# A change to a kernel

A Trainium2 kernel in raw Bass. Each change is traced through the code before it is run; then its result is given, and at the end why.

## The inputs

From the reference program:

~~~python
D_MODEL = 1024
BATCH = 1
SEQ = 256
DEPTH = 1
DEC_BATCH = 8
DEC_SEQ = 8
PAST_LEN = 2048
PAGE_SIZE = 128
MIX_WIDTH = D_MODEL
POOL_WIDTH = MIX_WIDTH // 2
POOL_WINDOWS = (2, 4, 8, 16)
POOL_GROUPS = len(POOL_WINDOWS)
POOL_GROUP_DIM = POOL_WIDTH // POOL_GROUPS
POOL_MAX = max(POOL_WINDOWS)
DN_WIDTH = MIX_WIDTH - POOL_WIDTH
DN_HEAD_DIM = 128
DN_HEADS = DN_WIDTH // DN_HEAD_DIM
CONV_W = 4
DN_CHUNK = 64
IN_WIDTH = POOL_WIDTH + 4 * DN_WIDTH + 2 * DN_HEADS
N_EXPERTS = 32
TOP_K = 4
D_FF = D_MODEL
SWIGLU_LIMIT = 7.0
SWIGLU_ALPHA = 1.702
MOE_BLOCK = 128
PLE_DIM = 256
NORM_EPS = 1e-6
kernel_name = "hybrid_pool_gdn_moe_ple_step"
~~~

The reference program's inputs, by name, type and shape:

~~~text
x_prompt: float32 [1, 256, 1024]
x_sample: float32 [8, 8, 1024]
state_pool: float32 [1, 8, 15, 512]
state_conv: float32 [1, 8, 3, 1536]
state_ssm: float32 [1, 8, 4, 128, 128]
p_prompt: float32 [1, 1, 256, 256]
p_sample: float32 [1, 8, 8, 256]
ln_mix: float32 [1, 1024]
w_in: float32 [1, 1024, 2568]
pool_w: float32 [1, 4, 128, 128]
pool_scale: float32 [1, 512]
conv_w: float32 [1, 4, 1536]
a_log: float32 [1, 4]
dt_bias: float32 [1, 4]
dn_norm: float32 [1, 128]
w_out: float32 [1, 1024, 1024]
ln_moe: float32 [1, 1024]
router_w: float32 [1, 1024, 32]
router_b: float32 [1, 32]
w_gate: float32 [1, 32, 1024, 1024]
b_gate: float32 [1, 32, 1024]
w_up: float32 [1, 32, 1024, 1024]
b_up: float32 [1, 32, 1024]
w_down: float32 [1, 32, 1024, 1024]
b_down: float32 [1, 32, 1024]
ln_ple: float32 [1, 1024]
w_ple_gate: float32 [1, 1024, 1024]
w_ple: float32 [1, 256, 1024]
final_norm: float32 [1024]
~~~

## The kernel

This version passes the check below. Parts that the changes do not touch are left out, as marked.

~~~python
from contextlib import ExitStack
import concourse.bass as bass
from concourse import mybir
F32 = mybir.dt.float32
I32 = mybir.dt.int32
ALU = mybir.AluOpType
ACT = mybir.ActivationFunctionType
AX_X = mybir.AxisListType.X
P = 128
D_MODEL = 1024
KT = D_MODEL // P
SEQ = 256
DB, DS = 8, 8
NSAMP = DB * DS
T = SEQ + NSAMP
TILES = [(0, P), (P, P), (SEQ, NSAMP)]
NT = len(TILES)
POOL_W = 512
WINDOWS = (2, 4, 8, 16)
PG = len(WINDOWS)
PH = max(WINDOWS) - 1
HEADS = 4
CONV = 4
CH = CONV - 1
QKV_T = 3 * HEADS
IN_W = POOL_W + 4 * HEADS * P + 2 * HEADS
NB_IN = 5
E = 32
TOPK = 4
FF = 1024
LIMIT = 7.0
ALPHA = 1.702
PLE = 256
EPS = 1e-6
CAP = 64
PAIRS = E // 2
EPAD = E + 2
RING = 8
SLOT = 4096
CPM = 4
CPP = 3 * CPM
NCH = PAIRS * CPP
UEW = (PH + SEQ) + DB * (PH + DS)
# ... lines 44 to 49 stand in the diff
def chain(eng, own):
    counts = {}
    def step(ins, s=None, value=None):
        s = own if s is None else s
        counts[s.name] = counts.get(s.name, 0) + 1
        ins.then_inc(s, 1)
        eng.wait_ge(s, counts[s.name] if value is None else value)
    return step
def trunk_kernel(nc, d, o):
    with ExitStack() as ctx:
        def sb(name, shape, dt=F32):
            return ctx.enter_context(nc.sbuf_tensor(name, shape, dt))
        def sem(name):
            return ctx.enter_context(nc.semaphore(name))
        ring = sb("ring", [P, RING, SLOT])
        X = sb("x_resid", [P, NT * D_MODEL])
        H = sb("h_region", [P, QKV_T * T])
        HT = sb("ht_region", [P, KT * T])
        Q = sb("q_region", [P, QKV_T * QEW])
        U = sb("u_region", [P, PG * UEW])
        Z = sb("z_region", [P, 2 * D_MODEL])
        ident = sb("ident", [P, P])
        ones = sb("ones", [P, P])
        causal = sb("causal", [P, P])
# ... lines 74 to 79 stand in the diff
        wrout = sb("wrout", [P, KT, E])
# ... lines 81 to 88 stand in the diff
        PS = ctx.enter_context(nc.psum_tensor("ps", [P, 8, 512], F32))
        x3 = X[:, :].rearrange("p (t d) -> p t d", t=NT)
        h3 = H[:, 0:NT * D_MODEL].rearrange("p (t d) -> p t d", t=NT)
# ... lines 92 to 150 left out
        st_conv = ring[0:DB * CH, 7, 0:QKV_T * P]
        st_pool = ring[0:DB * PH, 7, 1536:2048]
        vrows = ring[0:77, 7, 2048:2176]
# ... lines 154 to 169 stand in the diff
        Lg, gtm, eqm, cum, sel, exq = (rt(i) for i in range(6))
        m8 = Q[:, 1700:1724].rearrange("p (t e) -> p t e", t=NT)
        ngt = Q[:, 1724:1727]
        den = Q[:, 1727:1730]
        cnt = Q[:, 1730:1762]
        flg = Q[:, 1762:1826].rearrange("p (e b) -> p e b", b=2)
# ... lines 176 to 183 stand in the diff
        wpg = ring[:, 6:8, :].rearrange("p s (k f) -> p (s k) f", k=4)
        sg3 = Q[:, 0:3072].rearrange("p (t f) -> p t f", t=NT)
        fnb = U[:, 0:1024]
# ... lines 187 to 195 left out
        bias_in = sem("bias_in")
        chunk_in = [sem(f"chunk_in{c}") for c in range(2 * CPP)]
        ovch_in = [sem(f"ovch_in{c}") for c in range(OV_CHUNKS)]
        wpg_in = sem("wpg_in")
        tail_in = sem("tail_in")
        out_done = sem("out_done")
        chunk_used = sem("chunk_used")
        ov_used = sem("ov_used")
        win_used = sem("win_used")
        filled = [sem(f"filled{b}") for b in range(8)]
        drained = [sem(f"drained{b}") for b in range(8)]
# ... lines 207 to 215 left out
        a_step = sem("a_step")
        g_step = sem("g_step")
        v_mark = sem("v_mark")
# ... lines 219 to 225 stand in the diff
            + ["ss2", "exq", "ss3"] + [f"ss4{t}" for t in range(NT)])}
        g_ready = sem("g_ready")
        small_zero = sem("small_zero")
# ... lines 229 to 238 left out
        v_ov = sem("v_ov")
        pair_sel = sem("pair_sel")
# ... lines 241 to 244 left out
        ovy_act = sem("ovy_act")
        hid_act = sem("hid_act")
        ov_sel = sem("ov_sel")
        ovg_act = sem("ovg_act")
        ovs_act = sem("ovs_act")
        ovh_act = sem("ovh_act")
# ... lines 251 to 255 left out
        def nxt(name, banks=range(8)):
            banks = list(banks)
            use(name, banks[rr[0] % len(banks)])
            rr[0] += 1
# ... lines 260 to 279 left out
        for s in range(1, LEVELS):
            ts = [t for t in range(NT) if t < 2 or s < 3]
# ... lines 282 to 294 left out
        for t in range(NT):
            for hf in range(2):
                nxt(f"op{t}{hf}")
# ... lines 298 to 308 stand in the diff
        for n in (["pT0", "pT1"] + [f"tT{t}{hf}" for t in range(NT) for hf in range(2)]
                  + [f"{w}{t}{hf}" for t in range(NT) for hf in range(2) for w in ("pg", "pp")]):
            nxt(n, range(6))
        def bank(name):
            return PS[:, uses[name][0], :]
        def can_fill(eng, name):
            b, k = uses[name]
            if k:
                eng.wait_ge(drained[b], k)
        def is_filled(eng, name):
            b, k = uses[name]
            eng.wait_ge(filled[b], k + 1)
        def is_drained(eng, name):
            b, k = uses[name]
            eng.wait_ge(drained[b], k + 1)
        def fsem(name):
            return filled[uses[name][0]]
# ... lines 326 to 337 left out
        def ov_chunk(e, c):
            w = chunk_src["gud"[c // 2]][bass.ds(e, 1)]
            r = (c % 2) * 4 * P
            return w[:, r:r + 4 * P, :].rearrange("a (k p) f -> p (a k) f", p=P)
        block = ctx.enter_context(nc.Block())
        @block.sync
        def _(sp):
# ... lines 345 to 378 left out
                         d["w_out"][0, 512:1024].rearrange("(k p) f -> p k f", p=P)).then_inc(wout_in, 16)
            for t in range(NT):
                is_drained(sp, f"oT{t}")
# ... lines 382 to 392 stand in the diff
                    is_filled(sp, "op21")
                else:
                    sp.wait_ge(s0_stored, 16)
                load_chunk(sp, c, 0, chunk_in[c])
            with sp.Fori(0, PAIRS // 2 - 1) as i:
                for c in range(2 * CPP):
                    cc = (c + RING) % (2 * CPP)
                    e = i * 4 + 4 * ((c + RING) // (2 * CPP)) + 2 * (cc // CPP)
                    sp.wait_ge(chunk_used, i * (2 * CPP) + c + 1)
                    load_chunk(sp, cc, e, chunk_in[cc])
            last = (PAIRS // 2 - 1) * 2 * CPP
            for c in range(2 * CPP - RING):
# ... lines 405 to 422 stand in the diff
                sp.dma_start(pin[0:n, t, :], src).then_inc(tail_in, 16)
            sp.dma_start(wple, d["w_ple"][0].rearrange("(k p) f -> p k f", p=P)).then_inc(tail_in, 16)
            sp.dma_start(fnb, d["final_norm"].rearrange("(a f) -> a f", a=1).broadcast_to([P, D_MODEL])
                         ).then_inc(tail_in, 16)
            for t, (t0, n) in enumerate(TILES):
                sp.wait_ge(v_mark, VM[f"yout{t}"])
# ... lines 429 to 434 left out
        def _(pool):
# ... lines 436 to 462 left out
            for s in range(1, LEVELS):
# ... lines 464 to 466 left out
                step(g.memset(vs, 1.0))
                step(g.affine_select(out=vs, in_=vs, compare_op=ALU.is_ge, fill=0.0, base=-z,
# ... lines 469 to 474 stand in the diff
            is_drained(pool, "sc")
            for c in [4, 5, 6, 7, 0, 1, 2, 3, 8, 9, 10, 11]:
                is_drained(pool, f"pr{c + 4}")
                step(g.tensor_copy(clast[:, c, :].rearrange("p (b r) -> p b r", b=DB),
                                   sample_cols(qe, c, CH, DS, CH)), packed)
            is_drained(pool, "sp")
            for c in range(PG):
                is_drained(pool, f"pr{c}")
# ... lines 483 to 502 left out
        def _(act):
# ... lines 504 to 510 left out
            def copy(out, in_, name):
                is_filled(act, name)
                step(a.activation(out, in_, ACT.Copy), dsem(name), uses[name][1] + 1)
# ... lines 514 to 530 left out
                step(ins, dsem("sp") if c == PG - 1 else None, uses["sp"][1] + 1)
# ... lines 532 to 596 left out
            act.wait_ge(v_mark, VM["S2"])
            act.dma_start(o[4][0, 0].rearrange("h d e -> d h e"), S1).then_inc(ssm_stored, 16)
            act.wait_ge(v_mark, VM["S0"])
            act.dma_start(o[7][0].rearrange("b h d e -> d b h e"), s0).then_inc(s0_stored, 16)
            act.wait_ge(v_mark, VM["x2"])
# ... lines 602 to 604 left out
            root(rstd[:, :])
            is_filled(act, "lg")
# ... lines 607 to 613 stand in the diff
            NSTEP = 8
            with act.Fori(0, PAIRS // 2) as i:
                for half in range(2):
                    n0 = [0]
                    def lstep(ins, s, v):
                        ins.then_inc(s, 1)
                        act.wait_ge(s, v)
                    def aux(k, out, in_):
                        l = 13 * half + k
                        b, m = 6 + l % 2, l // 2
                        act.wait_ge(filled[b], base[b] + 1 + m + i * 13)
                        lstep(a.activation(out, in_, ACT.Copy), drained[b], base[b] + 1 + m + i * 13)
                    act.wait_ge(g_act, i * 2 + half + 2)
# ... lines 627 to 631 left out
                    aux(10, SgT[1 - half][:, :, :],
                        PS[:, 6 + (13 * half + 10) % 2, 0:384].rearrange("p (t s) -> p t s", t=NT))
                    act.wait_ge(chunk_used, i * (2 * CPP) + (half + 1) * CPP)
                    lstep(a.activation(ybuf, PS[:, 4:6, :].rearrange("p b f -> p (b f)"), ACT.Copy),
# ... lines 636 to 659 stand in the diff
                     a_mark if t == NT - 1 else None, AM["ss3"] if t == NT - 1 else None)
            root(rstd[:, :])
            copy(pT[:, 0, :], bank("pT0")[:, 0:T], "pT0")
            copy(pT[:, 1, :], bank("pT1")[:, 0:T], "pT1")
            for t, (t0, n) in enumerate(TILES):
                for hf in range(2):
                    nm = f"pg{t}{hf}"
                    is_filled(act, nm)
                    step(a.activation(sg3[0:n, t, hf * 512:(hf + 1) * 512], bank(nm)[0:n, :], ACT.Sigmoid),
                         dsem(nm), uses[nm][1] + 1)
# ... lines 670 to 675 left out
        def _(pe):
            mm = nc.tensor.matmul
            seen = [0] * 8
            def fill(name):
                b, k = uses[name]
                assert k == seen[b], (name, k, seen[b])
                seen[b] += 1
                can_fill(pe, name)
                return PS[:, b, :]
            def tr(out, in_):
                n = in_.shape[0]
                return nc.tensor.transpose(out, in_, ident[0:n, 0:n])
# ... lines 688 to 698 left out
            last.then_inc(fsem("sp"), 1)
            def transposes(prefix):
                for t, (t0, n) in enumerate(TILES):
                    for hf in range(2):
                        ps = fill(f"{prefix}{t}{hf}")
                        for k in range(4):
                            c0 = (hf * 4 + k) * P
# ... lines 706 to 852 left out
            for h in range(HEADS):
                pe.wait_ge(v_mark, VM[f"vm{h}"])
                for q in range(2):
                    nm = f"ns{h}{'ab'[q]}"
# ... lines 857 to 881 left out
            last.then_inc(fsem("lg"), 1)
            is_drained(pe, "lg")
# ... lines 884 to 886 left out
            last.then_inc(fsem("lgT"), 1)
            pe.wait_ge(v_mark, VM["sel"])
            ps = fill("rk")
            for t in range(NT):
                for u in range(t):
                    mm(ps[:, t * E:(t + 1) * E], ones[:, :], sel[:, u, :], start=(u == 0), stop=False)
                mm(ps[:, t * E:(t + 1) * E], strict[:, :], sel[:, t, :], start=(t == 0), stop=True)
# ... lines 894 to 904 stand in the diff
                    for t in range(NT):
                        last = mm(ps, Ssel[:, t, :], h3[:, t, hf * 512:(hf + 1) * 512], start=(t == 0), stop=(t == NT - 1))
                    last.then_inc(sm_, 1)
            def turn(k0, fills, src):
                for hf in range(2):
                    ps, sm_ = fills(k0 + hf)
                    for k in range(4):
# ... lines 912 to 923 stand in the diff
            is_drained(pe, "g0a"), is_drained(pe, "g0b")
            turn(2, lambda k: (fill(names[k]), fsem(names[k])), xg)
# ... lines 926 to 928 left out
            last.then_inc(fsem("sgt0"), 1)
            is_drained(pe, "xt0b")
            is_drained(pe, "xt0a"), is_drained(pe, "sgt0")
# ... lines 932 to 934 left out
            with pe.Fori(0, PAIRS // 2) as i:
                for half in range(2):
                    pair = i * 2 + half
                    def aux(k):
                        l = 13 * half + k
                        b, m = 6 + l % 2, l // 2
# ... lines 941 to 950 stand in the diff
                            for kk in range(2):
                                k = (c - c0) * 2 + kk
                                for hf in range(2):
# ... lines 954 to 960 stand in the diff
                    pe.wait_ge(drained[6], base[6] + i * 13 + 7 * half)
                    pe.wait_ge(drained[7], base[7] + i * 13 + 6 * half)
                    pe.wait_ge(g_act, pair + 1)
                    product(0, 0, xgT, 0)
                    pe.wait_ge(up_act, pair + 1)
                    product(CPM, 2, xgT, 1)
# ... lines 967 to 972 stand in the diff
                            mm(ps[0:n, :], SgT[1 - half][:, t, 0:n], ybuf[:, hf * 512:(hf + 1) * 512],
                               start=True, stop=True).then_inc(sm_, 1)
                    pe.wait_ge(hid_act, pair + 1)
                    turn(8, aux, ubuf)
                    ps, sm_ = aux(10)
                    for t in range(NT):
# ... lines 979 to 985 stand in the diff
                    for hf in range(2):
                        ps, sm_ = fillb(t * 2 + hf)
                        mm(ps[0:n, :], sg[:, t, 0:n], ybuf[:, hf * 512:(hf + 1) * 512], start=True, stop=True
                           ).then_inc(sm_, 1)
            def last_bank(k):
                b, m = 6 + k % 2, k // 2
                pe.wait_ge(drained[b], base[b] + 13 * (PAIRS // 2) + m)
                return PS[:, b, :], filled[b]
# ... lines 994 to 1040 stand in the diff
                for t, (t0, n) in enumerate(TILES):
                    last = tr(ps[:, t0:t0 + n], pin[0:n, t, k * P:(k + 1) * P])
                last.then_inc(fsem(f"pT{k}"), 1)
            pe.wait_ge(v_mark, VM["h3"])
            transposes("tT")
            for t in range(NT):
                for hf in range(2):
                    is_drained(pe, f"tT{t}{hf}")
            pe.wait_ge(wpg_in, 16)
            is_drained(pe, "pT0"), is_drained(pe, "pT1")
# ... lines 1051 to 1062 left out
        def _(dve):
# ... lines 1064 to 1067 left out
            def mark(ins, name):
                marked[0] += 1
                assert VM[name] == marked[0], (name, VM[name], marked[0])
                ins.then_inc(v_mark, 1)
                dve.wait_ge(v_mark, marked[0])
            def drain(ins, name):
                step(ins, dsem(name), uses[name][1] + 1)
# ... lines 1075 to 1237 left out
            mark(v.tensor_tensor(S1, S1, ps4("S2", P, P), ALU.add), "S2")
            drain(v.tensor_copy(oss[:, 0:1], bank("S2")[:, 0:1]), "S2")
# ... lines 1240 to 1277 left out
            for t, (t0, n) in enumerate(TILES):
                ins = v.tensor_scalar(h3[0:n, t, :], x3[0:n, t, :], rstd[0:n, t:t + 1], None, ALU.mult)
# ... lines 1280 to 1283 left out
            for t, (t0, n) in enumerate(TILES):
                ins = v.tensor_copy(Lg[0:n, t, :], bank("lgT")[0:n, t * E:(t + 1) * E])
# ... lines 1286 to 1288 left out
            mark(v.tensor_tensor(exq[:, :, :], Lg[:, :, :], m8[:, :, 0:1].broadcast_to([P, NT, E]), ALU.subtract), "m8")
# ... lines 1290 to 1313 left out
            drain(v.tensor_copy(cnt, bank("rk")[:, NT * E:(NT + 1) * E]), "rk")
            def select(out_sem, value, half, rank_pair, gate_pair, experts):
                io = iotaf[:, 0:CAP].unsqueeze(1).unsqueeze(1).broadcast_to([P, NT, 2, CAP])
                sv = Ssel.rearrange("p t (a s) -> p t a s", a=2)
                gv = Sgat.rearrange("p t (a s) -> p t a s", a=2)
                rv = rank_pair.rearrange("p a t -> p t a").unsqueeze(3).broadcast_to([P, NT, 2, CAP])
# ... lines 1320 to 1336 stand in the diff
                return (xgT[:, k0:k0 + 4, :], name.rearrange("p (k s) -> p k s", k=4), w, ALU.mult)
# ... lines 1338 to 1343 stand in the diff
                step(v.tensor_copy(evec[:, :, bi], iotaf[:, 0:E]))
            flat = flg.rearrange("p e b -> p (e b)")
            step(v.tensor_tensor_scan(pos, ones[:, 0:2 * E], flat, 0.0, ALU.mult, ALU.add))
            step(v.tensor_tensor(evec, evec, flg, ALU.mult))
# ... lines 1348 to 1357 stand in the diff
            is_filled(dve, "sgt0")
            with dve.Fori(0, PAIRS // 2) as i:
                VPP = 3 + 2
                for half in range(2):
                    pair = i * 2 + half
                    cnt_ = [0]
                    def lstep(ins):
                        cnt_[0] += 1
                        k = half * VPP + cnt_[0]
                        ins.then_inc(v_loop, 1)
                        dve.wait_ge(v_loop, i * (2 * VPP) + k)
                    def lmark(ins, s, value):
                        ins.then_inc(s, 1)
                        dve.wait_ge(s, value)
                    def aux(k, op, *args):
                        l = 13 * half + k
                        b, m = 6 + l % 2, l // 2
                        dve.wait_ge(filled[b], base[b] + 1 + m + i * 13)
                        lmark(op(*args), drained[b], base[b] + 1 + m + i * 13)
                    def auxbank(k):
# ... lines 1378 to 1389 stand in the diff
                    lstep(v.scalar_tensor_tensor(out=ubuf, in0=ubuf, scalar=1.0, in1=gbuf, op0=ALU.add, op1=ALU.mult))
                    dve.wait_ge(sig_act, pair + 1)
                    lmark(v.tensor_tensor(ubuf, ubuf, sbuf_, ALU.mult), hid_act, pair + 1)
                    for t, (t0, n) in enumerate(TILES):
                        for hf in range(2):
                            k = 2 + 2 * t + hf
                            xs = x3[0:n, t, hf * 512:(hf + 1) * 512]
# ... lines 1397 to 1401 left out
            def add_y(fillb, value):
                for t, (t0, n) in enumerate(TILES):
                    for hf in range(2):
                        b, at = fillb(t * 2 + hf)
                        dve.wait_ge(filled[b], at)
                        xs = x3[0:n, t, hf * 512:(hf + 1) * 512]
                        v.tensor_tensor(xs, PS[0:n, b, :], xs, ALU.add).then_inc(drained[b], 1)
# ... lines 1409 to 1455 stand in the diff
            for t, (t0, n) in enumerate(TILES):
                ins = v.tensor_scalar(h3[0:n, t, :], x3[0:n, t, :], rstd[0:n, t:t + 1], None, ALU.mult)
                mark(ins, "h3") if t == NT - 1 else step(ins)
            evac_hT("tT", "ln_ple")
            for t, (t0, n) in enumerate(TILES):
                for hf in range(2):
                    cs = slice(hf * 512, (hf + 1) * 512)
                    is_drained(dve, f"pg{t}{hf}")
                    nm = f"pp{t}{hf}"
                    is_filled(dve, nm)
                    drain(v.tensor_tensor(sg3[0:n, t, cs], bank(nm)[0:n, :], sg3[0:n, t, cs], ALU.mult), nm)
                    ins = v.tensor_tensor(x3[0:n, t, cs], x3[0:n, t, cs], sg3[0:n, t, cs], ALU.add)
# ... lines 1468 to 1496 left out
~~~

## The check

Each version is built for the chip and then run in the instruction-level simulator with its race detector on. The run must end, and the outputs must be finite and agree with the reference within bounds. A version can fail by a data race, a semaphore race, a deadlock, NaN or inf, wrong values, a read of memory that it has not written, or a refusal by the build. The simulator fills memory that was never written with NaN and refuses most reads of bytes that still belong to an earlier tile.

## Change 1, to the kernel above

~~~diff
--- before.py
+++ after.py
@@ -44,6 +44,9 @@
 QEW = (CH + SEQ) + DB * (CH + DS)
 LEVELS = 7
 OV_MAX = (T * TOPK - 1) // CAP
+OV_PER = 4
+OV_GROUPS = -(-OV_MAX // OV_PER)
+OV_SLOTS = OV_PER * OV_GROUPS
 OV_OFF = [CAP, CAP + P]
 OV_CHUNKS = 6
 IN_ORDER = [2, 1, 3, 0, 4]
@@ -74,6 +77,7 @@
         strict = sb("strict", [P, P])
         seg = sb("seg", [NSAMP, NSAMP])
         segcausal = sb("segcausal", [NSAMP, NSAMP])
+        ident2 = sb("ident2", [2 * E, EPAD])
         lmask = sb("lmask", [P, LEVELS, P])
         iotaf = sb("iotaf", [P, P])
         vecs = sb("vecs", [P, 77])
@@ -81,8 +85,8 @@
         small = sb("small", [P, 160])
         rank = sb("rank", [P, EPAD, NT])
         gate = sb("gate", [P, EPAD, NT])
-        ov_off = sb("ov_off", [P, OV_MAX])
-        ov_e = sb("ov_e", [P, OV_MAX], I32)
+        ov_off = sb("ov_off", [P, OV_SLOTS])
+        ov_e = sb("ov_e", [P, OV_SLOTS], I32)
         ov_n = sb("ov_n", [P, 1], I32)
         ptmp = sb("ptmp", [P, UEW])
         iti = ptmp[:, 0:P].bitcast(I32)
@@ -154,16 +158,15 @@
         outrow = ring[:, 6, :]
         xg = HT[:, 0:1024]
         xgT = HT[:, 1024:2048].rearrange("p (k s) -> p k s", k=KT)
-        ind = HT[0:E, 2048:2304].rearrange("p (b s) -> p b s", b=2)
+        ind = HT[0:2 * E, 2048:2304].rearrange("p (b s) -> p b s", b=2)
         gbuf, ubuf, sbuf_, hidf = (Q[:, i * 1024:(i + 1) * 1024] for i in range(4))
         hidT = hidf.rearrange("p (k s) -> p k s", k=KT)
         ybuf = U[:, 0:1024]
         Ssel = U[:, 1024:1408].rearrange("p (t s) -> p t s", t=NT)
         Sgat = U[:, 1408:1792].rearrange("p (t s) -> p t s", t=NT)
         SgT = [H[:, 3072 + 384 * b:3456 + 384 * b].rearrange("p (t s) -> p t s", t=NT) for b in range(2)]
-        bgu = Z[0:E, :].rearrange("p (m f) -> p m f", m=2)
-        bdn = U[0:E, 0:1024]
-        GT = SgT[1][0:E]
+        biases = [Z[0:E, 0:1024], Z[0:E, 1024:2048], Z[E:2 * E, 0:1024]]
+        bias_rows = [slice(0, E), slice(0, E), slice(E, 2 * E)]
         def rt(i):
             return Q[:, 1024 + i * 96:1120 + i * 96].rearrange("p (t e) -> p t e", t=NT)
         logT = Q[0:E, 0:T]
@@ -176,8 +179,8 @@
         pos = Q[:, 1826:1890]
         evec = Q[:, 1890:1954].rearrange("p (e b) -> p e b", b=2)
         ovec = Q[:, 1954:2018].rearrange("p (e b) -> p e b", b=2)
-        ove_f = Q[:, 2018:2018 + OV_MAX]
-        cmp_ = Q[:, 2048:2048 + OV_MAX * 64].rearrange("p (j x) -> p j x", j=OV_MAX)
+        ove_f = Q[:, 2018:2018 + OV_SLOTS]
+        cmp_ = Q[:, 2048:2048 + OV_SLOTS * 64].rearrange("p (j x) -> p j x", j=OV_SLOTS)
         wple = ring[:, 0, 0:2048].rearrange("p (k f) -> p k f", k=2)
         pin = ring[:, 1, 0:768].rearrange("p (t f) -> p t f", t=NT)
         pT = ring[:, 1, 1024:1024 + 2 * T].rearrange("p (k t) -> p k t", k=2)
@@ -219,7 +222,7 @@
         a_mark = sem("a_mark")
         VM = {n: i + 1 for i, n in enumerate(
             ["ba", "sp_in", "g", "gcs"] + [f"diff{t}" for t in range(NT)] + [f"U{t}" for t in range(NT)]
-            + ["kd", "S2", "rs_o", "vm0", "vm1", "vm2", "vm3", "S0", "x2", "h2", "m8", "sel", "gates", "table",
+            + ["kd", "S2", "rs_o", "vm0", "vm1", "vm2", "vm3", "S0", "x2", "h2", "m8", "sel", "gates", "ybuf_zero", "table",
                "moe_done", "h3"] + [f"y{t}" for t in range(NT)] + [f"yout{t}" for t in range(NT)])}
         AM = {n: i + 1 for i, n in enumerate(
             ["ss", "exps", "ea", "lg", "gexp"] + [f"E{t}" for t in range(NT)]
@@ -298,11 +301,8 @@
         for t in range(NT):
             for hf in range(2):
                 nxt(f"rT{t}{hf}")
-        for n in ["lg", "lgT", "rk", "GT"]:
+        for n in ["lg", "lgT", "rk"]:
             nxt(n)
-        for t in range(NT):
-            for hf in range(2):
-                nxt(f"bd{t}{hf}")
         use("g0a", 6), use("g0b", 7), use("xt0a", 6), use("xt0b", 7), use("sgt0", 6)
         base = list(fills)
         ovbase = [n + 13 * (PAIRS // 2) + 3 for n in base]
@@ -382,11 +382,8 @@
             for t, (t0, n) in enumerate(TILES):
                 src = d["x_prompt"][0, t0:t0 + n] if t < 2 else d["x_sample"].rearrange("b s d -> (b s) d")
                 sp.dma_start(x3[0:n, t, :], src).then_inc(xagain_in, 16)
-            sp.dma_start(bgu[:, 0, :], d["b_gate"][0]).then_inc(bias_in, 16)
-            sp.dma_start(bgu[:, 1, :], d["b_up"][0]).then_inc(bias_in, 16)
-            sp.wait_ge(v_mark, VM["vm3"])
-            is_filled(sp, "ns3b")
-            sp.dma_start(bdn, d["b_down"][0]).then_inc(bias_in, 16)
+            for ap, n in zip(biases, ("b_gate", "b_up", "b_down")):
+                sp.dma_start(ap, d[n][0]).then_inc(bias_in, 16)
             load_chunk(sp, 4, 0, chunk_in[4])
             for c in range(5, 8):
                 if c < 7:
@@ -405,18 +402,24 @@
                 cc = c + RING
                 sp.wait_ge(chunk_used, last + c + 1)
                 load_chunk(sp, cc, E - 4 + 2 * (cc // CPP), chunk_in[cc])
-            sp.wait_ge(chunk_used, NCH)
-            sp.dma_start(wpg, d["w_ple_gate"][0].rearrange("(k p) f -> p k f", p=P)).then_inc(wpg_in, 16)
+            sp.wait_ge(chunk_used, NCH - CPM)
             sp.nop().then_inc(ov_used, OV_CHUNKS)
             sp.wait_ge(v_mark, VM["table"])
             n_ov = sp.value_load(ov_n[0:1, 0:1], min_val=0, max_val=OV_MAX)
-            with sp.Fori(0, OV_MAX) as j:
-                with sp.If(j < n_ov):
-                    e = sp.value_load(ov_e[0:1, bass.ds(j, 1)], min_val=0, max_val=E - 1)
-                    for c in range(OV_CHUNKS):
-                        sp.wait_ge(ov_used, j * OV_CHUNKS + c + 1)
-                        sp.dma_start(ring[:, c, :].rearrange("p (k f) -> p k f", k=4), ov_chunk(e, c)
-                                     ).then_inc(ovch_in[c], 16)
+            with sp.Fori(0, OV_GROUPS) as grp:
+                with sp.If(grp * OV_PER < n_ov):
+                    with sp.Fori(0, OV_PER) as jj:
+                        j = grp * OV_PER + jj
+                        with sp.If(j < n_ov):
+                            e = sp.value_load(ov_e[0:1, bass.ds(j, 1)], min_val=0, max_val=E - 1)
+                            for c in range(OV_CHUNKS):
+                                if c == CPM:
+                                    sp.wait_ge(chunk_used, NCH - 2)
+                                sp.wait_ge(ov_used, j * OV_CHUNKS + c + 1)
+                                sp.dma_start(ring[:, c, :].rearrange("p (k f) -> p k f", k=4), ov_chunk(e, c)
+                                             ).then_inc(ovch_in[c], 16)
+            sp.wait_ge(chunk_used, NCH)
+            sp.dma_start(wpg, d["w_ple_gate"][0].rearrange("(k p) f -> p k f", p=P)).then_inc(wpg_in, 16)
             sp.wait_ge(v_mark, VM["moe_done"])
             for t, (t0, n) in enumerate(TILES):
                 src = d["p_prompt"][0, 0, t0:t0 + n] if t < 2 else d["p_sample"][0].rearrange("b s d -> (b s) d")
@@ -469,6 +472,8 @@
                                      pattern=[[-2 * z, nb], [0, z]], channel_multiplier=1))
                 step(g.affine_select(out=vs, in_=vs, compare_op=ALU.is_ge, fill=0.0, base=2 * z - 1,
                                      pattern=[[2 * z, nb], [0, z]], channel_multiplier=-1))
+            step(g.tensor_copy(ident2[0:E, :], ident[0:E, 0:EPAD]))
+            step(g.tensor_copy(ident2[E:2 * E, :], ident[E:2 * E, E:E + EPAD]))
             step(g.memset(rank[:, E:EPAD, :], -1.0))
             step(g.memset(gate[:, E:EPAD, :], 0.0), consts)
             pool.wait_ge(h_ready, NT)
@@ -607,7 +612,6 @@
             step(a.activation(logT, bank("lg")[0:E, 0:T], ACT.Identity, bias=rb), dsem("lg"), uses["lg"][1] + 1)
             act.wait_ge(v_mark, VM["m8"])
             step(a.activation(exq[:, :, :], exq[:, :, :], ACT.Exp), a_mark, AM["exq"])
-            copy(GT[:, :, :], bank("GT")[0:E, 0:NT * P].rearrange("p (t s) -> p t s", t=NT), "GT")
             copy(xg[:, 0:512], bank("g0a"), "g0a")
             copy(xg[:, 512:1024], bank("g0b"), "g0b")
             copy(SgT[0][:, :, :], bank("sgt0")[:, 0:384].rearrange("p (t s) -> p t s", t=NT), "sgt0")
@@ -636,24 +640,27 @@
                           y_act, i * 2 + half + 2)
             act.wait_ge(v_mark, VM["table"])
             n_ov = act.value_load(ov_n[0:1, 0:1], min_val=0, max_val=OV_MAX)
-            with act.Fori(0, OV_MAX) as j:
-                with act.If(j < n_ov):
-                    def ovaux(k, out, in_):
-                        b, m = 6 + k % 2, k // 2
-                        act.wait_ge(filled[b], ovbase[b] + 1 + m + j * 7)
-                        ins = a.activation(out, in_, ACT.Copy)
-                        ins.then_inc(drained[b], 1)
-                        act.wait_ge(drained[b], ovbase[b] + 1 + m + j * 7)
-                    ovaux(0, xg[:, 0:512], PS[:, 6, :])
-                    ovaux(1, xg[:, 512:1024], PS[:, 7, :])
-                    act.wait_ge(ovg_act, j + 1)
-                    a.activation(sbuf_, gbuf, ACT.Sigmoid, scale=ALPHA).then_inc(ovs_act, 1)
-                    ovaux(4, hidf[:, 0:512], PS[:, 6, :])
-                    ovaux(5, hidf[:, 512:1024], PS[:, 7, :])
-                    ovaux(6, SgT[0][:, 0:2, :], PS[:, 6, 0:256].rearrange("p (t s) -> p t s", t=2))
-                    ovaux(7, SgT[0][:, 2, :], PS[:, 7, 0:128])
-                    act.wait_ge(ov_used, j * OV_CHUNKS + 2 * OV_CHUNKS)
-                    a.activation(ybuf, PS[:, 4:6, :].rearrange("p b f -> p (b f)"), ACT.Copy).then_inc(ovy_act, 1)
+            with act.Fori(0, OV_GROUPS) as grp:
+                with act.If(grp * OV_PER < n_ov):
+                    with act.Fori(0, OV_PER) as jj:
+                        j = grp * OV_PER + jj
+                        with act.If(j < n_ov):
+                            def ovaux(k, out, in_):
+                                b, m = 6 + k % 2, k // 2
+                                act.wait_ge(filled[b], ovbase[b] + 1 + m + j * 7)
+                                ins = a.activation(out, in_, ACT.Copy)
+                                ins.then_inc(drained[b], 1)
+                                act.wait_ge(drained[b], ovbase[b] + 1 + m + j * 7)
+                            ovaux(0, xg[:, 0:512], PS[:, 6, :])
+                            ovaux(1, xg[:, 512:1024], PS[:, 7, :])
+                            act.wait_ge(ovg_act, j + 1)
+                            a.activation(sbuf_, gbuf, ACT.Sigmoid, scale=ALPHA).then_inc(ovs_act, 1)
+                            ovaux(4, hidf[:, 0:512], PS[:, 6, :])
+                            ovaux(5, hidf[:, 512:1024], PS[:, 7, :])
+                            ovaux(6, SgT[0][:, 0:2, :], PS[:, 6, 0:256].rearrange("p (t s) -> p t s", t=2))
+                            ovaux(7, SgT[0][:, 2, :], PS[:, 7, 0:128])
+                            act.wait_ge(ov_used, j * OV_CHUNKS + 2 * OV_CHUNKS)
+                            a.activation(ybuf, PS[:, 4:6, :].rearrange("p b f -> p (b f)"), ACT.Copy).then_inc(ovy_act, 1)
             act.wait_ge(v_mark, VM["moe_done"])
             for t, (t0, n) in enumerate(TILES):
                 step(a.activation(h3[0:n, t, :], x3[0:n, t, :], ACT.Square, accum_out=ss[0:n, t:t + 1]),
@@ -894,11 +901,6 @@
             for u in range(NT):
                 last = mm(ps[:, NT * E:(NT + 1) * E], ones[:, :], sel[:, u, :], start=(u == 0), stop=(u == NT - 1))
             last.then_inc(fsem("rk"), 1)
-            pe.wait_ge(v_mark, VM["gates"])
-            ps = fill("GT")
-            for t in range(NT):
-                last = tr(ps[0:E, t * P:(t + 1) * P], gate[:, 0:E, t])
-            last.then_inc(fsem("GT"), 1)
             def gather(k0, fills, s_ready):
                 for hf in range(2):
                     ps, sm_ = fills(k0 + hf)
@@ -912,12 +914,7 @@
                         c0 = (hf * 4 + k) * P
                         last = tr(ps[:, k * P:(k + 1) * P], src[:, c0:c0 + P])
                     last.then_inc(sm_, 1)
-            is_drained(pe, "GT")
             pe.wait_ge(bias_in, 48)
-            for t, (t0, n) in enumerate(TILES):
-                for hf in range(2):
-                    mm(fill(f"bd{t}{hf}")[0:n, :], GT[:, t, 0:n], bdn[:, hf * 512:(hf + 1) * 512],
-                       start=True, stop=True).then_inc(fsem(f"bd{t}{hf}"), 1)
             pe.wait_ge(pair_sel, 1)
             names = ["g0a", "g0b", "xt0a", "xt0b", "sgt0"]
             gather(0, lambda k: (fill(names[k]), fsem(names[k])), None)
@@ -941,10 +938,9 @@
                         pe.wait_ge(drained[b], base[b] + m + i * 13)
                         return PS[:, b, :], filled[b]
                     def product(c0, b0, lhs, bias):
-                        if bias is not None:
-                            for hf in range(2):
-                                mm(PS[:, b0 + hf, :], ind[:, half, :], bgu[:, bias, hf * 512:(hf + 1) * 512],
-                                   start=True, stop=False, skip_group_check=True)
+                        for hf in range(2):
+                            mm(PS[:, b0 + hf, :], ind[bias_rows[bias], half, :],
+                               biases[bias][:, hf * 512:(hf + 1) * 512], start=True, stop=False, skip_group_check=True)
                         for c in range(c0, c0 + CPM):
                             pe.wait_ge(chunk_in[half * CPP + c], i * 32 + 32)
                             w = slot(half * CPP + c)
@@ -954,7 +950,7 @@
                                     for a_ in range(2):
                                         last = mm(PS[64 * a_:64 * a_ + 64, b0 + hf, :], lhs[:, k, 64 * a_:64 * a_ + 64],
                                                   w[:, a_, kk, hf * 512:(hf + 1) * 512],
-                                                  start=(bias is None and k == 0), stop=(k == KT - 1),
+                                                  start=False, stop=(k == KT - 1),
                                                   skip_group_check=True)
                             last.then_inc(chunk_used, 1)
                     pe.wait_ge(pair_sel, pair + 1)
@@ -967,6 +963,7 @@
                     pe.wait_ge(pair_sel, pair + 2)
                     gather(0, aux, None)
                     pe.wait_ge(y_act, pair + 1)
+                    pe.wait_ge(v_mark, VM["ybuf_zero"])
                     for t, (t0, n) in enumerate(TILES):
                         for hf in range(2):
                             ps, sm_ = aux(2 + 2 * t + hf)
@@ -979,7 +976,7 @@
                         last = tr(ps[:, t * P:(t + 1) * P], Sgat[:, t, :])
                     last.then_inc(sm_, 1)
                     turn(11, aux, xg)
-                    product(2 * CPM, 4, hidT, None)
+                    product(2 * CPM, 4, hidT, 2)
             pe.wait_ge(y_act, PAIRS + 1)
             def scatter(fillb, sg):
                 for t, (t0, n) in enumerate(TILES):
@@ -994,47 +991,49 @@
             scatter(last_bank, SgT[(PAIRS - 1) % 2])
             pe.wait_ge(v_mark, VM["table"])
             n_ov = pe.value_load(ov_n[0:1, 0:1], min_val=0, max_val=OV_MAX)
-            with pe.Fori(0, OV_MAX) as j:
-                with pe.If(j < n_ov):
-                    def ovaux(k):
-                        b, m = 6 + k % 2, k // 2
-                        pe.wait_ge(drained[b], ovbase[b] + m + j * 7)
-                        return PS[:, b, :], filled[b]
-                    def ovproduct(c0, b0, lhs, bias):
-                        if bias is not None:
-                            for hf in range(2):
-                                mm(PS[:, b0 + hf, :], ind[:, 0, :], bgu[:, bias, hf * 512:(hf + 1) * 512],
-                                   start=True, stop=False)
-                        for c in range(c0, c0 + 2):
-                            pe.wait_ge(ovch_in[c], j * 16 + 16)
-                            w = ring[:, c, :].rearrange("p (k f) -> p k f", k=4)
-                            for kk in range(4):
-                                k = (c - c0) * 4 + kk
+            with pe.Fori(0, OV_GROUPS) as grp:
+                with pe.If(grp * OV_PER < n_ov):
+                    with pe.Fori(0, OV_PER) as jj:
+                        j = grp * OV_PER + jj
+                        with pe.If(j < n_ov):
+                            def ovaux(k):
+                                b, m = 6 + k % 2, k // 2
+                                pe.wait_ge(drained[b], ovbase[b] + m + j * 7)
+                                return PS[:, b, :], filled[b]
+                            def ovproduct(c0, b0, lhs, bias):
                                 for hf in range(2):
-                                    last = mm(PS[:, b0 + hf, :], lhs[:, k, :], w[:, kk, hf * 512:(hf + 1) * 512],
-                                              start=(bias is None and k == 0), stop=(k == KT - 1))
-                            last.then_inc(ov_used, 1)
-                    def ovdrained(k):
-                        pe.wait_ge(drained[6 + k % 2], ovbase[6 + k % 2] + k // 2 + 1 + j * 7)
-                    pe.wait_ge(ov_sel, j + 1)
-                    gather(0, ovaux, None)
-                    ovdrained(0), ovdrained(1)
-                    turn(2, ovaux, xg)
-                    ovdrained(2), ovdrained(3)
-                    ovproduct(0, 0, xgT, 0)
-                    ovproduct(2, 2, xgT, 1)
-                    pe.wait_ge(ovh_act, j + 1)
-                    turn(4, ovaux, ubuf)
-                    for k, ts in ((6, (0, 1)), (7, (2,))):
-                        ps, sm_ = ovaux(k)
-                        for q, t in enumerate(ts):
-                            last = tr(ps[:, q * P:(q + 1) * P], Sgat[:, t, :])
-                        last.then_inc(sm_, 1)
-                    ovdrained(4), ovdrained(5)
-                    ovproduct(4, 4, hidT, None)
-                    pe.wait_ge(ovy_act, j + 1)
-                    ovdrained(6), ovdrained(7)
-                    scatter(lambda k: ovaux(8 + k), SgT[0])
+                                    mm(PS[:, b0 + hf, :], ind[bias_rows[bias], 0, :],
+                                       biases[bias][:, hf * 512:(hf + 1) * 512], start=True, stop=False)
+                                for c in range(c0, c0 + 2):
+                                    pe.wait_ge(ovch_in[c], j * 16 + 16)
+                                    w = ring[:, c, :].rearrange("p (k f) -> p k f", k=4)
+                                    for kk in range(4):
+                                        k = (c - c0) * 4 + kk
+                                        for hf in range(2):
+                                            last = mm(PS[:, b0 + hf, :], lhs[:, k, :], w[:, kk, hf * 512:(hf + 1) * 512],
+                                                      start=False, stop=(k == KT - 1))
+                                    last.then_inc(ov_used, 1)
+                            def ovdrained(k):
+                                pe.wait_ge(drained[6 + k % 2], ovbase[6 + k % 2] + k // 2 + 1 + j * 7)
+                            pe.wait_ge(ov_sel, j + 1)
+                            gather(0, ovaux, None)
+                            ovdrained(0), ovdrained(1)
+                            turn(2, ovaux, xg)
+                            ovdrained(2), ovdrained(3)
+                            ovproduct(0, 0, xgT, 0)
+                            ovproduct(2, 2, xgT, 1)
+                            pe.wait_ge(ovh_act, j + 1)
+                            turn(4, ovaux, ubuf)
+                            for k, ts in ((6, (0, 1)), (7, (2,))):
+                                ps, sm_ = ovaux(k)
+                                for q, t in enumerate(ts):
+                                    last = tr(ps[:, q * P:(q + 1) * P], Sgat[:, t, :])
+                                last.then_inc(sm_, 1)
+                            ovdrained(4), ovdrained(5)
+                            ovproduct(4, 4, hidT, 2)
+                            pe.wait_ge(ovy_act, j + 1)
+                            ovdrained(6), ovdrained(7)
+                            scatter(lambda k: ovaux(8 + k), SgT[0])
             pe.wait_ge(tail_in, 16 * 5)
             for k in range(2):
                 ps = fill(f"pT{k}")
@@ -1320,17 +1319,10 @@
                 ev = gate_pair.rearrange("p a t -> p t a").unsqueeze(3).broadcast_to([P, NT, 2, CAP])
                 return [v.tensor_tensor, (sv, io, rv, ALU.is_equal)], [v.tensor_tensor, (gv, sv, ev, ALU.mult)], \
                     [v.tensor_copy, (ind[:, half, :].rearrange("p (a s) -> p a s", a=2),
-                                     experts.unsqueeze(2).broadcast_to([E, 2, CAP]))]
+                                     experts.unsqueeze(2).broadcast_to([2 * E, 2, CAP]))]
             def run(op):
                 return op[0](*op[1])
-            for t, (t0, n) in enumerate(TILES):
-                for hf in range(2):
-                    nm = f"bd{t}{hf}"
-                    is_filled(dve, nm)
-                    xs = x3[0:n, t, hf * 512:(hf + 1) * 512]
-                    drain(v.tensor_tensor(xs, bank(nm)[0:n, :], xs, ALU.add), nm)
-            step(v.memset(ybuf, 0.0))
-            a1, a2, a3 = select(None, None, 0, rank[:, 0:2, :], gate[:, 0:2, :], ident[0:E, 0:2])
+            a1, a2, a3 = select(None, None, 0, rank[:, 0:2, :], gate[:, 0:2, :], ident2[:, 0:2])
             step(run(a1)), step(run(a2)), step(run(a3), pair_sel)
             def scaled_turn(name, k0):
                 w = vec("ln_moe", k0, 4).unsqueeze(2).broadcast_to([P, 4, P])
@@ -1338,6 +1330,7 @@
             for nm, k0 in (("xt0a", 0), ("xt0b", 4)):
                 is_filled(dve, nm)
                 drain(v.tensor_tensor(*scaled_turn(bank(nm), k0)), nm)
+            mark(v.memset(ybuf, 0.0), "ybuf_zero")
             for bi, off in enumerate(OV_OFF):
                 step(v.tensor_scalar(flg[:, :, bi], cnt, float(off), None, ALU.is_gt))
                 step(v.memset(ovec[:, :, bi], float(off)))
@@ -1348,10 +1341,10 @@
             step(v.tensor_tensor(ovec, ovec, flg, ALU.mult))
             dve.wait_ge(ssm_stored, 16)
             for src, dst in ((evec, ove_f), (ovec, ov_off[:, :])):
-                step(v.tensor_tensor(cmp_, pos.unsqueeze(1).broadcast_to([P, OV_MAX, 64]),
-                                     iotaf[:, 1:OV_MAX + 1].unsqueeze(2).broadcast_to([P, OV_MAX, 64]), ALU.is_equal))
+                step(v.tensor_tensor(cmp_, pos.unsqueeze(1).broadcast_to([P, OV_SLOTS, 64]),
+                                     iotaf[:, 1:OV_SLOTS + 1].unsqueeze(2).broadcast_to([P, OV_SLOTS, 64]), ALU.is_equal))
                 step(v.tensor_tensor(cmp_, cmp_, src.rearrange("p e b -> p (e b)").unsqueeze(1)
-                                     .broadcast_to([P, OV_MAX, 64]), ALU.mult))
+                                     .broadcast_to([P, OV_SLOTS, 64]), ALU.mult))
                 step(v.tensor_reduce(dst, cmp_, AX_X, ALU.add))
             step(v.tensor_copy(ov_e[:, :], ove_f))
             mark(v.tensor_copy(ov_n[:, :], pos[:, 63:64]), "table")
@@ -1378,12 +1371,12 @@
                         return PS[:, 6 + (13 * half + k) % 2, :]
                     e = i * 4 + 2 * half + 2
                     a1, a2, a3 = select(None, None, 1 - half, rank[:, bass.ds(e, 2), :], gate[:, bass.ds(e, 2), :],
-                                        ident[0:E, bass.ds(e, 2)])
+                                        ident2[:, bass.ds(e, 2)])
                     lstep(run(a1)), lstep(run(a2))
-                    lmark(run(a3), pair_sel, pair + 2)
                     dve.wait_ge(chunk_used, i * (2 * CPP) + half * CPP + CPM)
                     lmark(v.tensor_scalar(gbuf, PS[:, 0:2, :].rearrange("p b f -> p (b f)"), LIMIT, None, ALU.min),
                           g_act, pair + 2)
+                    lmark(run(a3), pair_sel, pair + 2)
                     dve.wait_ge(chunk_used, i * (2 * CPP) + half * CPP + 2 * CPM)
                     lmark(v.tensor_scalar(ubuf, PS[:, 2:4, :].rearrange("p b f -> p (b f)"), LIMIT, -LIMIT,
                                           ALU.min, ALU.max), up_act, pair + 2)
@@ -1409,47 +1402,50 @@
                         dve.wait_ge(drained[b], at)
             add_y(lambda k: (6 + k % 2, base[6 + k % 2] + 13 * (PAIRS // 2) + k // 2 + 1), None)
             n_ov = dve.value_load(ov_n[0:1, 0:1], min_val=0, max_val=OV_MAX)
-            with dve.Fori(0, OV_MAX) as j:
-                with dve.If(j < n_ov):
-                    e = dve.value_load(ov_e[0:1, bass.ds(j, 1)], min_val=0, max_val=E - 1)
-                    oc = [0]
-                    def ostep(ins):
-                        oc[0] += 1
-                        ins.then_inc(v_ov, 1)
-                        dve.wait_ge(v_ov, j * 5 + oc[0])
-                    def omark(ins, s):
-                        ins.then_inc(s, 1)
-                        dve.wait_ge(s, j + 1)
-                    def ovaux(k, op, *args):
-                        b, m = 6 + k % 2, k // 2
-                        dve.wait_ge(filled[b], ovbase[b] + 1 + m + j * 7)
-                        op(*args).then_inc(drained[b], 1)
-                        dve.wait_ge(drained[b], ovbase[b] + 1 + m + j * 7)
-                    rel = small[:, 156:159]
-                    ostep(v.tensor_scalar(rel, rank[:, bass.ds(e, 1), :].rearrange("p a t -> p (a t)"),
-                                          ov_off[:, bass.ds(j, 1)], None, ALU.subtract))
-                    ostep(v.tensor_tensor(Ssel, iotaf[:, :].unsqueeze(1).broadcast_to([P, NT, P]),
-                                          rel.unsqueeze(2).broadcast_to([P, NT, P]), ALU.is_equal))
-                    ostep(v.tensor_tensor(Sgat, Ssel, gate[:, bass.ds(e, 1), :].rearrange("p a t -> p (a t)")
-                                          .unsqueeze(2).broadcast_to([P, NT, P]), ALU.mult))
-                    omark(v.tensor_copy(ind[:, 0, :], ident[0:E, bass.ds(e, 1)].broadcast_to([E, P])), ov_sel)
-                    ovaux(2, v.tensor_tensor, *scaled_turn(PS[:, 6, :], 0))
-                    ovaux(3, v.tensor_tensor, *scaled_turn(PS[:, 7, :], 4))
-                    dve.wait_ge(ov_used, j * OV_CHUNKS + OV_CHUNKS + 2)
-                    omark(v.tensor_scalar(gbuf, PS[:, 0:2, :].rearrange("p b f -> p (b f)"), LIMIT, None, ALU.min), ovg_act)
-                    dve.wait_ge(ov_used, j * OV_CHUNKS + OV_CHUNKS + 4)
-                    ostep(v.tensor_scalar(ubuf, PS[:, 2:4, :].rearrange("p b f -> p (b f)"), LIMIT, -LIMIT,
-                                          ALU.min, ALU.max))
-                    ostep(v.scalar_tensor_tensor(out=ubuf, in0=ubuf, scalar=1.0, in1=gbuf, op0=ALU.add, op1=ALU.mult))
-                    assert oc[0] == 5
-                    dve.wait_ge(ovs_act, j + 1)
-                    omark(v.tensor_tensor(ubuf, ubuf, sbuf_, ALU.mult), ovh_act)
-                    for t, (t0, n) in enumerate(TILES):
-                        for hf in range(2):
-                            k = 8 + t * 2 + hf
-                            xs = x3[0:n, t, hf * 512:(hf + 1) * 512]
-                            ovaux(k, v.tensor_tensor, xs, PS[0:n, 6 + k % 2, :], xs, ALU.add)
-                    v.memset(small[:, 155:156], 0.0)
+            with dve.Fori(0, OV_GROUPS) as grp:
+                with dve.If(grp * OV_PER < n_ov):
+                    with dve.Fori(0, OV_PER) as jj:
+                        j = grp * OV_PER + jj
+                        with dve.If(j < n_ov):
+                            e = dve.value_load(ov_e[0:1, bass.ds(j, 1)], min_val=0, max_val=E - 1)
+                            oc = [0]
+                            def ostep(ins):
+                                oc[0] += 1
+                                ins.then_inc(v_ov, 1)
+                                dve.wait_ge(v_ov, j * 5 + oc[0])
+                            def omark(ins, s):
+                                ins.then_inc(s, 1)
+                                dve.wait_ge(s, j + 1)
+                            def ovaux(k, op, *args):
+                                b, m = 6 + k % 2, k // 2
+                                dve.wait_ge(filled[b], ovbase[b] + 1 + m + j * 7)
+                                op(*args).then_inc(drained[b], 1)
+                                dve.wait_ge(drained[b], ovbase[b] + 1 + m + j * 7)
+                            rel = small[:, 156:159]
+                            ostep(v.tensor_scalar(rel, rank[:, bass.ds(e, 1), :].rearrange("p a t -> p (a t)"),
+                                                  ov_off[:, bass.ds(j, 1)], None, ALU.subtract))
+                            ostep(v.tensor_tensor(Ssel, iotaf[:, :].unsqueeze(1).broadcast_to([P, NT, P]),
+                                                  rel.unsqueeze(2).broadcast_to([P, NT, P]), ALU.is_equal))
+                            ostep(v.tensor_tensor(Sgat, Ssel, gate[:, bass.ds(e, 1), :].rearrange("p a t -> p (a t)")
+                                                  .unsqueeze(2).broadcast_to([P, NT, P]), ALU.mult))
+                            omark(v.tensor_copy(ind[:, 0, :], ident2[:, bass.ds(e, 1)].broadcast_to([2 * E, P])), ov_sel)
+                            ovaux(2, v.tensor_tensor, *scaled_turn(PS[:, 6, :], 0))
+                            ovaux(3, v.tensor_tensor, *scaled_turn(PS[:, 7, :], 4))
+                            dve.wait_ge(ov_used, j * OV_CHUNKS + OV_CHUNKS + 2)
+                            omark(v.tensor_scalar(gbuf, PS[:, 0:2, :].rearrange("p b f -> p (b f)"), LIMIT, None, ALU.min), ovg_act)
+                            dve.wait_ge(ov_used, j * OV_CHUNKS + OV_CHUNKS + 4)
+                            ostep(v.tensor_scalar(ubuf, PS[:, 2:4, :].rearrange("p b f -> p (b f)"), LIMIT, -LIMIT,
+                                                  ALU.min, ALU.max))
+                            ostep(v.scalar_tensor_tensor(out=ubuf, in0=ubuf, scalar=1.0, in1=gbuf, op0=ALU.add, op1=ALU.mult))
+                            assert oc[0] == 5
+                            dve.wait_ge(ovs_act, j + 1)
+                            omark(v.tensor_tensor(ubuf, ubuf, sbuf_, ALU.mult), ovh_act)
+                            for t, (t0, n) in enumerate(TILES):
+                                for hf in range(2):
+                                    k = 8 + t * 2 + hf
+                                    xs = x3[0:n, t, hf * 512:(hf + 1) * 512]
+                                    ovaux(k, v.tensor_tensor, xs, PS[0:n, 6 + k % 2, :], xs, ALU.add)
+                            v.memset(small[:, 155:156], 0.0)
             mark(v.memset(small[:, 159:160], 0.0), "moe_done")
             dve.wait_ge(a_mark, AM["ss3"])
             rsqrt_of(rstd[:, :], ss[:, :], 1.0 / D_MODEL)
~~~

### Trace

1. The hunks, in order.
   - Constants: `OV_PER`=4, `OV_GROUPS`, `OV_SLOTS`.
   - New `ident2` [64, 34]; `ov_off` and `ov_e` widened.
   - `ind` doubled to 64 rows. `biases` puts b_down in Z[32:64, 0:1024]. `bdn` and `GT` are dropped.
   - `ove_f` and `cmp_` widened.
   - New mark `ybuf_zero`.
   - The `GT` and six `bd` bank uses are removed.
   - SP: bias loads lose two waits; overflow loads start earlier; the wpg load is moved.
   - Pool: two copies into `ident2`.
   - ACT: `GT` copy gone, overflow loop nested.
   - PE: `GT`/`bd` work gone, b_down enters banks 4 and 5 as a bias product, overflow loop nested.
   - DVE: `bd` adds gone, ybuf memset moved, `ind` write moved, loop nested.

2. Sizes. OV_MAX = 1279//64 = 19, so groups = 5 and slots = 20. QEW = 259+88 = 347, so Q has 4164 columns. `ove_f` is 2018:2038, below 2048. `cmp_` is 2048:3328, inside Q. `iotaf[:, 1:21]` is in range. Slot 20 matches `pos`==20, which cannot occur, so it sums to 0. The largest j is 4·4+3 = 19, legal in a 20-wide `ov_e`.

3. SBUF space in bytes per partition.
   - Ring 131072, X 12288, H 15360, HT 10240, Q 16656, U 7280, Z 8192: 201088.
   - ident, ones, causal, strict 2048; seg pair 512; ident2 136; lmask 3584; iotaf 512; vecs 308; wrout 1024; small 640; rank and gate 816; ov_off, ov_e, ov_n 164; ptmp 1820. Total 212652.
   - The Trainium skill's SBUF page gives 224−16, about 208 KiB, roughly 212,800 bytes. That leaves less than 200 bytes. Rounding each tensor to 32 bytes adds about 148, still inside. The allocator's exact rounding is not printed, so a small risk stays.

4. `ident2`. The rows 32:64 copy takes `ident[E:2*E, E:E+EPAD]`, columns 32:66, whose diagonal lands in columns 0..31; columns 32 and 33 are zero in both halves. The last prefetch has e = 28+2+2 = 32 and reads columns 32:34, in range. The copies come before the step that increments `consts`, and each step waits for itself.

5. b_down operands. lhsT is `ind[32:64, half, :]` and rhs is Z[32:64, ...]; both start at partition 32, with K=32, M=128, N=512, one bank. Start partitions of 32 are a legal row tile. `start=True` over all 128 partitions clears the bits of banks 4 and 5, and later products have `start=False`, so both 64-row halves accumulate. Is the bias weighted by the gate? ybuf then goes through SgT, the transpose of Sgat, so each row is multiplied by its gate, and empty slots have zero columns. That equals the removed GT·b_down sum, with overflow tokens served by `ovproduct(4, 4, hidT, 2)`.

6. Lifetime of `ind`. The down product of pair p now reads ind[half] late. The next write of that half is in DVE iteration p+1, which now follows `wait_ge(chunk_used, i * (2 * CPP) + half * CPP + CPM)`. For p=0: the writer waits for 16, while the down product ends at 12, and matmuls complete in program order. Middle p=7 ends at 96 and the writer waits for 100. Pair 15 writes ind[0], last read by pair 14. Deadlock from the move? PE needs pair_sel p+2 only at the gather after both gate and up products, and DVE needs just 4 gate chunks, so no cycle. In overflow, j's write follows DVE's draining of the scatter of j−1, which PE issued after its down product.

7. Banks 4 and 5. The bias matmul runs before any chunk wait; is ACT's read of the previous contents over? PE already passed `wait_ge(y_act, pair + 1)`. In overflow, `ovy_act` of j−1 and y_act 17 for j=0 do this.

8. ybuf and SgT[1] in pair 0. The scatter reads ybuf before any expert result; `wait_ge(v_mark, VM["ybuf_zero"])` covers the moved memset. Mark order gates, ybuf_zero, table matches DVE's order, so the assertion holds. The memset itself follows `is_filled` of xt0b, hence PE's `bias_in` wait and all earlier PE reads of U. SgT[1] = H[:, 3456:3840] previously had GT in rows 0:32 and old qkv contents elsewhere; now every row is old contents. The old scatter already read rows 32:128 there. H has exactly 3840 columns, and finite values times zero give zero. The writing lines are left out.

9. Removed bank uses. Banks 0..5 are written by products without a fill wait. The last nine uses before are now rT×6, lg, lgT, rk, covering all 8 banks. PE waits for lg; lgT and rk are drained by DVE before `pair_sel`, which PE waits for. The rT drains precede the logits product in lines left out. `base` comes from the shortened list on every engine alike, and `fill` asserts the counts. PE's lost `gates` wait is replaced by the later `pair_sel`.

10. SP bias loads. Z rows 32:64 share the guard of rows 0:32, `is_drained(sp, f"oT{t}")`. `bias_in` still reaches 48. The waits on vm3 and ns3b protected `bdn` in U, now unused. Did they also shield chunk 4, the next load into slot 4? What slot 4 holds during the sample state update is left out; chunks 5 to 7 carry their own waits (op21, s0_stored), and chunk 4 has none of its own, only the `is_drained(sp, f"oT{t}")` waits ahead of the bias loads. This remains unproved.

11. SP overflow. NCH = 192, and chunk c uses slot c%8. At 188 used, slots 0..3 (chunks 184..187) are free. Slots 4 and 5 (188, 189) need 190, which is `NCH - 2` at c == CPM. Slots 6 and 7 for `wpg` wait for 192. The nop gives ov_used 6; j=0 waits for 1..6, and j=1 c=0 waits for 7, PE's first increment. PE increments only after the loads, so these stay ordered. wpg is loaded with or without overflow.

12. Nested loops. All four engines use the same j = grp·4+jj and the same test on `n_ov`, so counts such as `ovbase + m + j*7`, `j*5+oc` and `j*16+16` are unchanged. Skipped trips change nothing on any engine.

13. Weighing. The bias move, the `ind` lifetime and the ring handover each close on a printed line. The riskiest new access is b_down's late read of `ind`, closed by the moved `pair_sel` write after `chunk_used`. The remaining doubts are slot 4's earlier contents and the few spare bytes; neither shows a fault. The forecast is a pass.

Verdict before the run: it passes the check (chance of passing: 77 in 100).

### Result

The version passed the check.

## Why change 1 passed

A near version failed with a data race:

~~~text
RaceCondition: Single-core race (core 0)
WRITE(ht_region) without proper synchronization with prior op READ(ht_region) which is PE instruction #821, but this WRITE is only synchronized with PE instructions through #819.
Prior Instruction I-2402 :  PE Matmult out=[dt.float32@ps_set+2560:[[4096, 128], [1, 512]]] in=[dt.float32@z_region_set+66048:[[2048, 32], [1, 512]], dt.float32@ht_region_set+83968:[[2560, 32], [1, 128]]] start_tensor_calc=True stop_tensor_calc=False tile_size=(32, 128) tile_position=(32, 0) 
[cut]
~~~

From that version to this one:

~~~diff
--- before.py
+++ after.py
@@ -1374,8 +1374,8 @@
                                         ident2[:, bass.ds(e, 2)])
                     lstep(run(a1)), lstep(run(a2))
-                    lmark(run(a3), pair_sel, pair + 2)
                     dve.wait_ge(chunk_used, i * (2 * CPP) + half * CPP + CPM)
                     lmark(v.tensor_scalar(gbuf, PS[:, 0:2, :].rearrange("p b f -> p (b f)"), LIMIT, None, ALU.min),
                           g_act, pair + 2)
+                    lmark(run(a3), pair_sel, pair + 2)
                     dve.wait_ge(chunk_used, i * (2 * CPP) + half * CPP + 2 * CPM)
                     lmark(v.tensor_scalar(ubuf, PS[:, 2:4, :].rearrange("p b f -> p (b f)"), LIMIT, -LIMIT,
~~~

The place most easily broken is the indicator tile `ind`. The change adds a third reader: `product(2 * CPM, 4, hidT, 2)` now reads `ind[bias_rows[bias], half, :]` at the end of a pair. Before the change that product had no bias, so nothing in it read `ind`.

The line that keeps it right is `dve.wait_ge(chunk_used, i * (2 * CPP) + half * CPP + CPM)`, which now precedes `run(a3)`. The half that pair 0 reads is rewritten in DVE's trip for pair 1. There the wait is for 16, while pair 0's twelve chunks end at 12. TensorE matmuls complete in program order, as the Trainium skill's TensorE page states, so that count puts pair 0's bias matmuls in the past.

In the near version `lmark(run(a3), pair_sel, pair + 2)` stood before the wait. The message names the reader: output at 2560, which is bank 5; moving operand `z_region` from row 32; stationary operand `ht_region` at 83968, which is row 32, column 2048, the first half of `ind`. The cut message does not name the writer, ordered only through #819; the repair moves only this `run(a3)` and the race is gone, so it is this write. The deciding rule comes from the message: a write needs synchronization with the prior read of those bytes. Harm on a chip: not run.

The trace in hindsight. Step 6 decided it: it found the late read of `ind`, recounted 16 against 12 and 100 against 96, and named as the guard the `chunk_used` wait that the moved write now follows. 

The build accepted the space, which settles step 3's doubt over the few spare bytes. The simulator run also reported nothing about step 10's open question, what slot 4 held before chunk 4, though the lines that show its earlier use are still unprinted. Steps 8, 9 and 10 rested partly on left-out lines: the earlier contents of `SgT[1]`, the `rT` drains and the earlier use of slot 4.

To carry over. When a later matmul becomes a new reader of a double-buffered operand, find the next write of that same half on the other engine and check that the wait in front of it counts past the new read, not only past the old ones.
